# A change to a kernel

A Trainium2 kernel in raw Bass. Each change is traced through the code before it is run; then its result is given, and at the end why.

## The inputs

From the reference program:

~~~python
D_MODEL = 1024
BATCH = 1
SEQ = 512
DEPTH = 2
N_HEADS = 16
N_KV_HEADS = 2
HEAD_DIM = 64
GROUP = N_HEADS // N_KV_HEADS
ROT_DIM = HEAD_DIM // 4
ROPE_THETA = 500000.0
WINDOW = 128
BLOCK = 128
CONV_CH = D_MODEL // 2
CONV_WIDTH = 31
D_FF = -(-(8 * D_MODEL) // (3 * 256)) * 256
EPS = 1e-6
Q_W = N_HEADS * HEAD_DIM
KV_W = N_KV_HEADS * HEAD_DIM
IN_W = Q_W + 2 * KV_W + 2 * CONV_CH + 2 * D_MODEL
SPLITS = tuple(int(s) for s in np.cumsum([Q_W, KV_W, KV_W, CONV_CH, CONV_CH, D_MODEL])[:])
DEPTH_2 = 1
EXPAND = 2
D_MIX = EXPAND * D_MODEL
D_SSD = D_MIX // 2
D_SB = D_MIX - D_SSD
N_SSD_HEADS = D_SSD // HEAD_DIM
N_SB_HEADS = D_SB // HEAD_DIM
SSD_GROUPS = 2
SSD_STATE = 128
CONV_WIDTH_2 = 4
D_CONV = D_SSD + 2 * SSD_GROUPS * SSD_STATE
SSD_CHUNK = 128
SB_BLOCK = 128
D_FF_2 = -(-8 * D_MODEL // (3 * 256)) * 256
N_MOD = 6
IN_SPLITS = [int(s) for s in np.cumsum([D_SSD, D_CONV, N_SSD_HEADS, D_SB, D_SB])]
D_IN_PROJ = IN_SPLITS[-1] + D_SB
def setup_inputs(seed=0):
    out = dict(first_inputs(seed))
    for name, value in second_inputs(seed + 1).items():
        if name != "x":
            out[name + "_2"] = value
    return out
def setup_inputs(seed=0):
    import zlib
    import numpy as np
    out = dict(_drawn_inputs(seed))
    spreads = {}
    factors = {'norm_mix': 4.391,
     'q_norm': 8.0,
     'k_norm': 8.0,
     'sinks': 8.0,
     'conv_b': 2.93,
     'conv_ln_g': 5.027,
     'conv_ln_b': 5.571,
     'norm_ffn': 2.827,
     'b_ada_2': 5.878,
     'norm1_w_2': 8.0,
     'conv_b_2': 64.0,
     'd_skip_2': 200.0,
     'ssd_norm_w_2': 173.07,
     'q_norm_w_2': 80.627,
     'k_norm_w_2': 86.918,
     'norm2_w_2': 22.727}
    for name, (base, spread) in spreads.items():
        noise = np.random.default_rng([zlib.crc32(name.encode()), seed]).standard_normal(out[name].shape)
        drawn = base * np.exp(spread * noise) if base else spread * noise
        out[name] = __import__('jax').numpy.asarray(drawn.astype(out[name].dtype))
    for name, factor in factors.items():
        out[name] = (out[name] * factor).astype(out[name].dtype)
    return out
~~~

## The kernel

This version passes the check below. Parts that the changes do not touch are left out, as marked.

~~~python
import concourse.bass as bass
from concourse import mybir
from contextlib import ExitStack
F32, F32R, BF16, I32 = mybir.dt.float32, mybir.dt.float32r, mybir.dt.bfloat16, mybir.dt.int32
ACT, ALU = mybir.ActivationFunctionType, mybir.AluOpType
AX = mybir.AxisListType
P, T, D = 128, 512, 1024
KT = D // P
BLK = T // P
DEPTH = 2
HD, NH = 64, 16
FT = 22
# ... lines 13 to 15 left out
RW, RR = 4, 2
C_U, C_K, C_Q, C_V, C_GATE, C_CO, C_WO, C_GU, C_DN = 0, 8, 9, 17, 18, 34, 38, 46, 90
C_LAYER = 112
B_DT, B_XBC, B_Z, B_V, B_Q, B_K, B_WO, B_GU, B_DN = 0, 1, 13, 21, 29, 37, 45, 61, 105
# ... lines 20 to 22 left out
    at, out = 0, {}
# ... lines 24 to 36 left out
def build(nc, x_t, stream, ada, params, consts, masks, out_t):
    ctx = ExitStack()
    with ctx:
        def sb(name, shape, dt=F32, on=ctx):
            return on.enter_context(nc.sbuf_tensor(name, shape, dt))
        def stage(name):
            return ctx.enter_context(nc.semaphore(name))
# ... lines 44 to 47 left out
        with ExitStack() as region:
            soft_hi, soft_lo = sb("soft_hi", [P, 2, 1280], F32R, region), sb("soft_lo", [P, 2, 1280], F32R, region)
            weight = sb("weight", [P, 2, 1280], F32, region)
            later_sum, earlier_sum, all_sum = (sb(n, [P, P], F32R, region) for n in ("later_sum", "earlier_sum", "all_sum"))
        hh, hl = sb("hh", [P, KT, T], F32R), sb("hl", [P, KT, T], F32R)
        raw = sb("raw", [P, RR, D])
# ... lines 54 to 69 left out
        with ExitStack() as region:
# ... lines 71 to 73 left out
            prob_t = sb("prob_t", [P, 2, 2, 4, P], F32, region)
# ... lines 75 to 119 left out
        bank = ctx.enter_context(nc.psum_tensor("bank", [P, 8, T], F32))
        flat = bank[:, :, :].rearrange("p a t -> p (a t)")
        tmp_flat = tmp[:, :, :].rearrange("p a t -> p (a t)")
        mod_part = tmp_flat[:, 4 * T:4 * T + 96]
        SB_AT, SB_ALL, SB_FIRST = {0: 0, 1: 512, 2: 896, 3: 1152}, 1280, 896
        SB_BANK = [{j: (3 * e + min(j, 2)) * T + (2 * P if j == 3 else 0) for j in range(BLK)} for e in range(2)]
        part_at = [slice(SB_FIRST, SB_ALL), slice(0, SB_FIRST)]
        part_cols = [SB_ALL - SB_FIRST, SB_FIRST]
# ... lines 128 to 131 left out
        logit = [[flat[:, SB_BANK[e][2]:SB_BANK[e][2] + part_cols[0]], flat[:, SB_BANK[e][0]:SB_BANK[e][0] + part_cols[1]]] for e in range(2)]
# ... lines 133 to 135 left out
        raw_in = [stage(f"raw_in{i}") for i in range(RR)]
# ... lines 137 to 149 left out
        turned, turned_out, kept_out, pv_ready, pv_out = (stage(n) for n in ("turned", "turned_out", "kept_out", "pv_ready", "pv_out"))
# ... lines 151 to 170 left out
        logit_ready, abs_ready, log_exp, log1p_ready, soft_ready, cum_ready, weight_ready, o_ready, oh_ready, ol_ready = (
            stage(n) for n in ("logit_ready", "abs_ready", "log_exp", "log1p_ready", "soft_ready", "cum_ready", "weight_ready", "o_ready", "oh_ready", "ol_ready"))
        tap_ready, tap_added = stage("tap_ready"), stage("tap_added")
        y_summed, square_split = stage("y_summed"), stage("square_split")
        quads_out, quads_turned = stage("quads_out"), stage("quads_turned")
        mean_out, var_out, gated = stage("mean_out"), stage("var_out"), stage("gated")
        co_ready, co_out = stage("co_ready"), stage("co_out")
        conv_summed, ln_summed = stage("conv_summed"), stage("ln_summed")
        square_sums = stage("square_sums")
        sum_ready = stage("sum_ready")
        down_ready = stage("down_ready")
# ... lines 182 to 187 stand in the diff
        def par_l(l, name, j=0, n=1):
            at = l * LAYER_COLS + LAYER_PARAMS[name][0] + j
            return par[:, at:at + n]
        def par_m(name, j=0, n=1, rows=P):
            at = DEPTH * LAYER_COLS + MIX_PARAMS[name][0] + j
            return par[0:rows, at:at + n]
        def cst_of(name):
            at, n = CONSTS[name]
# ... lines 196 to 200 left out
        SQ_MIX, SQ_QK, SQ_LN, SQ_FFN, SQ_LAYER = 0, 8, 17, 21, 29
        M_U, M_K, M_KNORM, M_V, M_VT, M_GU, M_LAYER = 0, 8, 12, 18, 19, 21, 65
        M_Q = [9, 10, 11, 13, 14, 15, 16, 17]
        R_AT, R_ROWS = 48, 32
        TURN_AT = [C_Q + 4, C_GATE + 1]
        STEP_AT, TURN_AHEAD_OF = C_GATE + 2, C_GATE + 4
        R_TILES = [[KT, 0, 1, 2], [3, 4, 5, 6], [7]]
        R_BATCH = {t: (b, i) for b, tiles in enumerate(R_TILES) for i, t in enumerate(tiles)}
# ... lines 209 to 214 stand in the diff
        QUAD_SUMS = 5
        CB, MB, SB, RB = C_BLOCK2, DEPTH * M_LAYER, DEPTH * SQ_LAYER, ROOTS * DEPTH
        M_DT, M_XBC, M_Z, M_SQ, M_OUT = 0, 1, 13, 21, 37
        S_NORM1, S_SSD, S_HEADS, S_NORM2 = 0, 8, 16, 32
        N1, N2 = 2 * DEPTH, 2 * DEPTH + 1
        XN = 16 * DEPTH
        SSD_EARLY, SSD_STEP = 14, 6
        TAPS_U, TAPS_Q = [3, 4, 4, 4, 4, 5], [6, 6, 7, 8, 8, 7, 8, 7]
# ... lines 223 to 229 left out
        def piece(t, p, e):
            return 4 * t + 2 * p + e
        def ssd_blocks(t):
            return range(SSD_EARLY, 24) if t == 0 else range(SSD_STEP * t + 18, min(SSD_STEP * t + 24, KT * KT))
        def ssd_tile_after(t, i):
            n = ssd_blocks(t)[i] + 1
            return n // KT - 1 if n % KT == 0 else None
# ... lines 237 to 240 left out
        within = [[tmp[:, 2, :], tmp[:, 3, :]], [cos, sin]]
# ... lines 242 to 251 left out
        half_cols = [slice(0, T // 2), slice(T // 2, T)]
# ... lines 253 to 263 left out
        def rotary(t, first, n):
            at = slice(R_AT + first, R_AT + first + n)
            return k[at, :] if t == KT else q[at, t, :]
        def group(g):
            return g % 4, g // 4
        def kept_before(l, g):
            return 12 * l + g - (g + 3) // 4
        def score_block(g, w):
# ... lines 272 to 277 stand in the diff
        block = ctx.enter_context(nc.Block())
        @block.sync
        def _(sp):
            sp.dma_start(raw[:, 0, :], stream[0]).then_inc(raw_in[0], 16)
            sp.dma_start(par[:, 0:KT], params[:, 0:KT]).then_inc(norm_in, 16)
            sp.dma_start(raw[:, 1, :], stream[1]).then_inc(raw_in[1], 16)
            for s in range(RR):
                sp.wait_ge(lo_ready, s + 1)
                sp.dma_start(raw[:, s, :], stream[RR + s]).then_inc(raw_in[s], 16)
# ... lines 287 to 291 left out
            def refill(c):
                sp.wait_ge(lo_ready, c - RR + 1)
                sp.dma_start(raw[:, c % RR, :], stream[c]).then_inc(raw_in[c % RR], 16)
            def refills(first, end):
                passes = (end - first) // RR
                with sp.Fori(0, passes) as i:
                    for s in range(RR):
                        sp.wait_ge(lo_ready, i * RR + (first + s - RR + 1))
                        sp.dma_start(raw[:, (first + s) % RR, :], stream[bass.ds(i * RR + (first + s), 1)].rearrange("a p n -> p (a n)")).then_inc(raw_in[(first + s) % RR], 16)
                for c in range(first + passes * RR, end):
# ... lines 302 to 315 left out
            done = 2 * RR
            for l in range(DEPTH):
                c0 = l * C_LAYER
                ahead = RW + RR
# ... lines 320 to 338 left out
        def _(pool):
            def rest(c, slot, raw_slot):
                pool.wait_ge(hi_ready, c + 1)
                nc.gpsimd.tensor_tensor(wl[:, slot, :], raw[:, raw_slot, :], wh[:, slot, :].bitcast(F32),
                                        ALU.subtract).then_inc(lo_ready, 1)
            def rests(first, end):
                passes = (end - first) // RW
                with pool.Fori(0, passes) as i:
                    for s in range(RW):
                        rest(i * RW + (first + s), (first + s) % RW, (first + s) % RR)
                for c in range(first + passes * RW, end):
                    rest(c, c % RW, c % RR)
# ... lines 351 to 365 left out
            def step_values(l):
                pool.wait_ge(lin_free, M_LAYER * l + M_VT + 2)
                nc.gpsimd.tensor_tensor(v_step[:, 1:BLK, :], v[:, 1:BLK, :], v[:, 0:BLK - 1, :], ALU.subtract).then_inc(v_stepped, 1)
            done = 2
            pool.wait_ge(lo_ready, 2)
            for l in range(DEPTH):
# ... lines 372 to 374 left out
                for i in range(C_U + 2, C_GATE + 16):
# ... lines 376 to 378 left out
                    rest(c + RW, (c + RW) % RW, (c + RW) % RR)
# ... lines 380 to 403 left out
            for t in range(KT):
# ... lines 405 to 407 left out
                rest(c, c % RW, c % RR)
# ... lines 409 to 412 left out
            for i in range(16):
                square_rest(i)
                c = q0 + RW + i
                rest(c, c % RW, c % RR)
                if i + 4 < KT:
                    ssd_rest(i + 4)
            pairs_from = CB + B_WO + 1 + RW
            rest(q0 + RW + 16, (q0 + RW + 16) % RW, (q0 + RW + 16) % RR)
            def soft_rest(t, p, e):
                pool.wait_ge(soft_ready, piece(t, p, e) + 1)
                nc.gpsimd.tensor_tensor(soft_lo[:, e, part_at[p]], soft[e][:, part_at[p]], soft_hi[:, e, part_at[p]].bitcast(F32), ALU.subtract).then_inc(soft_split, 1)
            def join_third(t, e):
                pool.wait_ge(third_ready, 2 * t + e + 1)
                at = log1p[e][:, SB_AT[2] + P:SB_AT[2] + 2 * P]
                nc.gpsimd.tensor_tensor(at, at, soft[e][:, SB_AT[3]:SB_AT[3] + P], ALU.add).then_inc(third_joined, 1)
            def join_second(t, e):
                pool.wait_ge(log1p_ready, piece(t, 1, e) + 1)
                pool.wait_ge(soft_ready, piece(t, 0, e) + 1)
                at = log1p[e][:, SB_AT[1] + P:SB_AT[1] + 3 * P]
                nc.gpsimd.tensor_tensor(at, at, soft[e][:, SB_AT[2]:SB_AT[2] + 2 * P], ALU.add).then_inc(second_joined, 1)
            def later_keys_rest(t):
                for e in range(2):
# ... lines 435 to 441 stand in the diff
                    join_second(t, e)
                for e in range(2):
# ... lines 444 to 453 stand in the diff
            links = [0]
            def link(instruction):
                links[0] += 1
                instruction.then_inc(act_linked, 1)
                act.wait_ge(act_linked, links[0])
            af = nc.scalar.activation
            n_chunks = N_CHUNKS
            def round_chunk(c, wait_used=True):
                if isinstance(c, int) and c >= n_chunks:
                    return
                return round_slot(c, c % RW, c % RR, 16 * (c // RR + 1), wait_used)
            def round_slot(c, slot, raw_slot, landed, wait_used=True):
# ... lines 466 to 468 left out
                af(wh[:, slot, :], raw[:, raw_slot, :], ACT.Copy).then_inc(hi_ready, 1)
            def square(item, src):
                if item >= 2:
                    act.wait_ge(sq_used, item - 1)
                af(tmp[:, item % 2, :], src, ACT.Square).then_inc(sq_ready, 1)
            def root_of(item, dst, src, mean):
                act.wait_ge(sq_used, item)
                af(dst, src, ACT.Sqrt, bias=eps[0:src.shape[0], :], scale=mean).then_inc(root_ready, 1)
# ... lines 477 to 481 left out
            def first_gained(t):
                act.wait_ge(x_in[t // 2], 16)
                af(hh[:, t, :], x[:, t, :], ACT.Copy, scale=par_l(0, "norm_mix", t)).then_inc(hh_ready, 1)
# ... lines 485 to 503 left out
            for l in range(DEPTH):
                c0, m0, s0 = l * C_LAYER, l * M_LAYER, l * SQ_LAYER
                if l:
                    for t in range(KT):
                        act.wait_ge(x_new, 16 * l - 8 + t + 1)
                        af(hh[:, t, :], x[:, t, :], ACT.Copy, scale=par_l(l, "norm_mix", t)).then_inc(hh_ready, 1)
# ... lines 510 to 515 left out
                def products(i):
                    n = PRODUCTS_AT.get(i, 0)
                    for j in range(multiplied[0], multiplied[0] + n):
# ... lines 519 to 522 left out
                        else:
                            if j > 4:
                                act.wait_ge(tap_added, N_ADDS * l + j - 4)
                            af(th[:, 0, 4 + (j - 1) % 4, :], glu[:, 1, j:j + T], ACT.Copy, scale=w).then_inc(tap_ready, 1)
# ... lines 527 to 548 left out
                for t in range(KT):
# ... lines 550 to 553 left out
                    af(q[:, t, :], bank[:, M_Q[t] % 4, :], ACT.Copy, scale=par_l(l, "qk_gain", 1 + t)).then_inc(lin_free, 1)
# ... lines 555 to 559 left out
                af(tmp[:, QUAD_SUMS, :], bank[:, 4, :], ACT.Copy).then_inc(quads_out, 1)
# ... lines 561 to 578 left out
                def exps(g):
# ... lines 580 to 584 left out
                    for i in range(4):
                        at = n * NH + 2 * (2 * j + i % 2) + i // 2
                        af(prob[:, g % 2, i, :], folded[:, i, :], ACT.Exp,
                           bias=neg_max[:, g % 2, i:i + 1], scale=q_scale[:, at:at + 1], accum_out=den[:, g % 2, i:i + 1])
                    act.wait_ge(max_ready, 2 * (16 * l + g) + 2)
                    af(sink_exp[:, g % 2, :], sink_arg[:, g % 2, :], ACT.Exp).then_inc(exp_ready, 1)
                def merged_hi(m):
                    act.wait_ge(merged, KT * l + m + 1)
                    af(mh[:, m, :], tmp[:, 4 + m % 2, :], ACT.Copy, scale=0.5).then_inc(mh_ready, 1)
                def after_out(i):
                    act.wait_ge(used, c0 + C_CO + i + 1)
                    round_chunk(c0 + C_CO + i + RW)
                exps(0)
                exps(1)
                gate(2)
                def probs_out(g):
                    act.wait_ge(turned, 16 * l + g + 1)
                    if g >= 2:
                        act.wait_ge(pv_ready, 16 * l + g - 1)
# ... lines 604 to 612 stand in the diff
                        for t in (0, 1) if g == LN_NORM + 1 else (2, 3):
                            act.wait_ge(conv_normed, CT * l + t + 1)
                            af(conv[:, t, :], conv[:, t, :], ACT.Identity, bias=par_l(l, "ln_b", t), scale=par_l(l, "ln_g", t)).then_inc(conv_scaled, 1)
                    if g in (LN_TANH, LN_TANH + 1):
                        for t in (0, 1) if g == LN_TANH else (2, 3):
                            act.wait_ge(conv_scaled, CT * l + t + 1)
                            af(tmp[:, LN_TMP[t], :], conv[:, t, :], ACT.Tanh, scale=0.5).then_inc(conv_tanh, 1)
                    if g == 0:
                        gate(3)
                    if g + AHEAD < 16:
                        exps(g + AHEAD)
                    if g == 0:
                        products(C_GATE + 2)
                    if g == LN_MEAN:
                        for t in range(CT):
                            act.wait_ge(centred, CT * l + (t + 1 if t < 3 else CT))
                            af(tmp[:, LN_TMP[t], :], conv[:, t, :], ACT.Square).then_inc(sq_ready, 1)
                    if g == LN_HI:
                        for t in range(CT):
                            act.wait_ge(silu_ready, CT * l + t + 1)
# ... lines 633 to 639 stand in the diff
                probs_out(13)
                exps(15)
                attention_out(13)
                merged_hi(0)
                after_out(0)
                probs_out(14)
                merged_hi(1)
                merged_hi(2)
                after_out(1)
                attention_out(14)
# ... lines 650 to 655 left out
                attention_out(15)
                merged_hi(6)
                merged_hi(7)
                for t in range(KT):
# ... lines 660 to 663 left out
                    af(hh[:, t, :], x[:, t, :], ACT.Copy, scale=par_l(l, "norm_ffn", t)).then_inc(hh_ready, 1)
# ... lines 665 to 668 left out
                with act.Fori(0, FT // 2) as i:
                    for p in range(2):
# ... lines 671 to 673 left out
                        round_slot(i * 4 + (cg + 2 * p + RW), s, s % RR, i * 32 + 16 * ((cg + 2 * p + RW) // RR + 1))
                        act.wait_ge(ffn_act, i * 2 + (pg + p + 1))
                        af(ah[:, bass.ts(i * 2 + p, T)], tmp[:, 4 + p, :], ACT.Copy).then_inc(ah_ready, 1)
                        s = (cg + 2 * p + 1) % RW
                        round_slot(i * 4 + (cg + 2 * p + 1 + RW), s, s % RR, i * 32 + 16 * ((cg + 2 * p + 1 + RW) // RR + 1))
# ... lines 679 to 691 left out
            def norm1_gain(t):
                af(norm1_gained[:, t, :], x[:, t, :], ACT.Copy, scale=mod_gain[:, 0, t:t + 1]).then_inc(gained, 1)
# ... lines 694 to 698 left out
            for t in range(6):
                act.wait_ge(x_new, XN - 8 + t + 1)
                norm1_square(t, slice(0, T)).then_inc(sq_ready, 1)
# ... lines 702 to 707 left out
            for u in range(2 * KT):
                h, t = u // KT, u % KT
                act.wait_ge(xn_ready, u + 1)
                af(hh[:, t, half_cols[h]], norm1_shift[u % 4], ACT.Copy).then_inc(hh_ready, 1)
# ... lines 712 to 721 left out
            af(neg_a[:, :], par_m("a_log"), ACT.Exp).then_inc(neg_a_ready, 1)
# ... lines 723 to 725 left out
            for i in range(XT + 1):
                act.wait_ge(used, CB + B_DT + i + 1)
                round_chunk(CB + B_DT + i + RW)
                if i == 3:
                    act.wait_ge(lin_free, MB + M_DT + 1)
                    link(af(acs_t[:, :], dt_t[:, :], ACT.Abs))
                    link(af(acs_t[:, :], acs_t[:, :], ACT.Exp, scale=-1.0))
                    af(acs_t[:, :], acs_t[:, :], ACT.Ln, bias=1.0).then_inc(dt_log, 1)
                if i == 11:
                    act.wait_ge(end_diff, 1)
                    af(whole[:, :, :].rearrange("p a b -> p (a b)"), bank[:, 7, END_AT:END_AT + BLK * NH], ACT.Exp)
                    af(to_end[:, :, :], to_end[:, :, :], ACT.Exp).then_inc(end_exp, 1)
# ... lines 738 to 741 left out
            def exp_within(t):
                for e in range(2):
                    act.wait_ge(run_diff, 2 * t + e + 1)
                    af(within[t % 2][e], within[t % 2][e], ACT.Exp).then_inc(diff_exp, 1)
            def exp_across(t):
                act.wait_ge(run_diff, 2 * t + 2)
                for e in range(2):
                    af(bank[:, e, :], bank[:, e, :], ACT.Exp).then_inc(run_exp, 1)
# ... lines 750 to 757 left out
            for t in range(KT):
# ... lines 759 to 765 left out
                if t == 0:
                    for g in range(2):
                        act.wait_ge(bn_turned, g + 1)
                        af(bn[:, g, :, :].rearrange("p a b -> p (a b)"), bank[:, 4 + g, :], ACT.Copy).then_inc(bn_out, 1)
            def copy_v(t):
# ... lines 771 to 773 left out
                af(v_tmp[t % 2][:, :], bank[:, V_BANK[t % 2], :], ACT.Copy).then_inc(v2_copied, 1)
                round_chunk(CB + B_V + t + RW)
            def put_v(t):
                act.wait_ge(v2_turned, t + 1)
                for b in range(BLK):
                    last = af(v2[:, b, t * P:t * P + P], bank[:, 7, b * P:b * P + P], ACT.Copy, scale=rstd_col[:, b:b + 1])
# ... lines 780 to 792 left out
            def head_square(i):
                item, src = SB + S_HEADS + i, q2[:, i, :] if i < 8 else k2[:, i - 8, :]
                act.wait_ge(lin_free, MB + M_SQ + i + 1)
                act.wait_ge(sq_used, item - 1)
                af(square_hi[:, i % 2, :], src, ACT.Square)
                af(tmp[:, item % 2, :], src, ACT.Square).then_inc(sq_ready, 1)
                act.wait_ge(used, CB + B_Q + i + 1)
                round_chunk(CB + B_Q + i + RW)
            for t in range(KT):
# ... lines 802 to 806 left out
                af(sh_[:, t, :], z[:, t, :], ACT.Copy).then_inc(ssdh_ready, 1)
# ... lines 808 to 818 left out
            def heads_out(t):
                act.wait_ge(o_ready, t + 1)
                af(oh[:, t, :], bank[:, 7, :], ACT.Copy).then_inc(oh_ready, 1)
            act.preload_act_table_set("natural_log_exp_and_others")
            def log_of(t, p):
                for heads in [(0,), (1,)] if p else [(0, 1)]:
                    for e in heads:
                        act.wait_ge(abs_ready, piece(t, p, e) + 1)
                        af(log1p[e][:, part_at[p]], log1p[e][:, part_at[p]], ACT.Exp, scale=-1.0).then_inc(log_exp, 1)
                    for e in heads:
                        act.wait_ge(log_exp, piece(t, p, e) + 1)
                        af(log1p[e][:, part_at[p]], log1p[e][:, part_at[p]], ACT.Ln, bias=1.0).then_inc(log1p_ready, 1)
# ... lines 831 to 837 stand in the diff
                if t:
                    act.wait_ge(o_ready, t)
                weights(t, 0)
                if t:
                    heads_out(t - 1)
                if t + 1 < PAIRS:
                    log_of(t + 1, 0)
                weights(t, 1)
                for i in range(len(ssd_blocks(t))):
                    m = ssd_tile_after(t, i)
                    if m is not None:
# ... lines 849 to 853 left out
            def gain_of(t):
                af(x_gained[:, t, :], x[:, t, :], ACT.Copy, scale=mod_gain[:, 1, t:t + 1]).then_inc(gained, 1)
# ... lines 856 to 869 left out
            for u in range(2 * KT):
                h, t = u // KT, u % KT
                act.wait_ge(xn_ready, 2 * KT + u + 1)
                af(hh[:, t, half_cols[h]], tmp[:, 2 + u % 4, half_cols[h]], ACT.Copy).then_inc(hh_ready, 1)
# ... lines 874 to 883 left out
            with act.Fori(0, FT // 2) as i:
                for p in range(2):
                    s = (cg + 2 * p) % RW
                    round_slot(i * 4 + (cg + 2 * p + RW), (cg + 2 * p) % RW, (cg + 2 * p) % RR, i * 32 + 16 * ((cg + 2 * p + RW) // RR + 1))
                    act.wait_ge(lin_free, i * 4 + (MG2 + 2 * p + 1))
                    af(tmp[:, 2 + p, :], tmp[:, 2 + p, :], ACT.Silu).then_inc(ffn_silu, 1)
                    round_slot(i * 4 + (cg + 2 * p + 1 + RW), (cg + 2 * p + 1) % RW, (cg + 2 * p + 1) % RR, i * 32 + 16 * ((cg + 2 * p + 1 + RW) // RR + 1))
                    act.wait_ge(ffn_act, i * 2 + (pg + p + 1))
                    af(ah[:, bass.ts(i * 2 + p, T)], tmp[:, 4 + p, :], ACT.Copy).then_inc(ah_ready, 1)
# ... lines 893 to 895 left out
        def _(dve):
# ... lines 897 to 903 left out
            def invert(dst, src):
                roots[0] += 1
                dve.wait_ge(root_ready, roots[0])
                nc.vector.reciprocal(dst, src).then_inc(rstd_ready, 1)
# ... lines 908 to 926 left out
            for l in range(DEPTH):
# ... lines 928 to 1053 left out
                def keep_own(g):
# ... lines 1055 to 1057 left out
                    if g >= 2:
                        dve.wait_ge(pv_ready, 16 * l + g - 1)
                    tt(prob_t[:, g % 2, 1, :, :], bank[:, turned_bank, :].rearrange("p (a b) -> p a b", a=4),
# ... lines 1061 to 1093 left out
                for g in range(CO_FROM):
# ... lines 1095 to 1098 left out
                    elif g < CO_FROM:
                        maxima(g + AHEAD)
# ... lines 1101 to 1115 left out
                    if g < CO_FROM:
# ... lines 1117 to 1127 left out
                        if g == LN_REST:
                            maxima(g + AHEAD)
                        if g in (4, 8, 12):
                            dve.wait_ge(pv_out, 16 * l + g)
# ... lines 1132 to 1135 left out
                        normalise(g + AHEAD)
# ... lines 1137 to 1168 left out
                dve.wait_ge(pv_out, 16 * l + 16)
# ... lines 1170 to 1217 left out
                for quarter in range(4):
                    at = slice(32 * quarter, 32 * quarter + 32)
# ... lines 1220 to 1352 left out
            def run_differences(t):
# ... lines 1354 to 1356 left out
                for e in range(2):
                    h, dst = 2 * t + e, within[t % 2][e]
# ... lines 1359 to 1371 left out
            def decayed_scores(t):
                for e in range(2):
                    dve.wait_ge(diff_exp, 2 * t + e + 1)
                    tt(within[t % 2][e], within[t % 2][e], cb[:, t // 4, :], ALU.mult).then_inc(within_ready, 1)
# ... lines 1376 to 1423 left out
            nc.vector.tensor_copy(later_sum[:, :], minus_later)
            tt(earlier_sum[:, :], minus_ones, minus_later, ALU.subtract)
            nc.vector.tensor_copy(all_sum[:, :], minus_ones).then_inc(sums_ready, 1)
            def absolute(t, p, e):
                dve.wait_ge(logit_ready, piece(t, p, e) + 1)
                ts(log1p[e][:, part_at[p]].bitcast(I32), logit[e][p].bitcast(I32), 0x7FFFFFFF, None, ALU.bitwise_and).then_inc(abs_ready, 1)
            def third_softplus(t, e):
                dve.wait_ge(log1p_ready, piece(t, 0, e) + 1)
                at, from_ = slice(SB_AT[3], SB_AT[3] + P), SB_BANK[e][3]
                stt(soft[e][:, at], flat[:, from_:from_ + P], 0.0, log1p[e][:, at], ALU.max, ALU.add).then_inc(third_ready, 1)
            def later_softplus(t, e):
                dve.wait_ge(third_joined, 2 * t + e + 1)
                if t:
                    dve.wait_ge(cum_ready, piece(t - 1, 1, e) + 1)
                at, from_ = slice(SB_AT[2], SB_AT[2] + 2 * P), SB_BANK[e][2]
                stt(soft_hi[:, e, part_at[0]], logit[e][0], 0.0, log1p[e][:, part_at[0]], ALU.max, ALU.add)
                stt(soft[e][:, at], flat[:, from_:from_ + 2 * P], 0.0, log1p[e][:, at], ALU.max, ALU.add).then_inc(soft_ready, 1)
            def first_softplus(t, e):
                dve.wait_ge(second_joined, 2 * t + e + 1)
                stt(soft_hi[:, e, part_at[1]], logit[e][1], 0.0, log1p[e][:, part_at[1]], ALU.max, ALU.add)
                stt(soft[e][:, part_at[1]], logit[e][1], 0.0, log1p[e][:, part_at[1]], ALU.max, ALU.add).then_inc(soft_ready, 1)
            def heads_out(t):
                dve.wait_ge(oh_ready, t + 1)
                tt(ol[:, t, :], bank[:, 7, :], oh[:, t, :].bitcast(F32), ALU.subtract).then_inc(ol_ready, 1)
            def add_ssd_after(t, i):
                if ssd_tile_after(t, i) is not None:
                    add_ssd(ssd_tile_after(t, i))
            for e in range(2):
                absolute(0, 0, e)
            for e in range(2):
                third_softplus(0, e)
# ... lines 1455 to 1465 stand in the diff
                first_softplus(t, 1)
                if len(ssd_blocks(t)) > 4:
                    add_ssd_after(t, len(ssd_blocks(t)) - 1)
                if t + 1 < PAIRS:
                    for e in range(2):
                        absolute(t + 1, 0, e)
                    for e in range(2):
                        third_softplus(t + 1, e)
# ... lines 1474 to 1535 left out
        def _(pe):
            mm = nc.tensor.matmul
            def three(dst, slot, blk, xh, xl, start, stop):
                w = slice(blk * P, blk * P + P)
# ... lines 1540 to 1587 left out
            for l in range(DEPTH):
                c0, m0, s0 = l * C_LAYER, l * M_LAYER, l * SQ_LAYER
                def lin(c, m, before=lambda kk: None):
                    if m >= 4:
                        pe.wait_ge(lin_free, m0 + m - 3)
                    elif l:
# ... lines 1594 to 1602 left out
                def quad_sums(b):
# ... lines 1604 to 1606 left out
                    for j in range(QUAD):
                        mm(bank[32 * j:32 * j + 32, 4, :], halves[:, 30 - 2 * b:62 - 2 * b], tmp[:, QUAD_TMP[j], :],
                           start=b == 0, stop=b == 1, skip_group_check=True).then_inc(sq_used, 1)
# ... lines 1610 to 1683 left out
                def scores(g):
                    n, j = group(g)
                    lo, b = (P if n == 0 else 0), 2 * (g % 2)
                    if g in (0, 4, 12):
                        b_rows = (0, 4, 12).index(g)
                        pe.wait_ge(rows_back[b_rows], 16 * len(R_TILES[b_rows]) * (l + 1))
                    if g == 0:
                        pe.wait_ge(consts_ready, 1)
                        pe.wait_ge(lin_free, m0 + M_VT + 1)
                        pe.wait_ge(gate_free, 16 * l + 1)
                    if g >= 2:
                        pe.wait_ge(exp_ready, 16 * l + g - 1)
                    for i in range(2):
                        c = i * 2 * P
                        for kv in range(2):
                            half = slice(HD * kv, HD * kv + HD)
                            if n == 0:
                                last = mm(bank[:, b + kv, c + lo:c + 2 * P], q[half, 2 * j + i, 0:P],
                                          k[half, 0:P], start=i == 0, stop=True, skip_group_check=True)
                                continue
                            for first in (0, P // 2):
                                last = mm(bank[first:first + P // 2, b + kv, c + first:c + first + KEYS], q[half, 2 * j + i, n * P + first:n * P + first + P // 2],
                                          k[half, (n - 1) * P + first:(n - 1) * P + first + KEYS], start=i == 0, stop=True, skip_group_check=True)
                    last.then_inc(scores_ready, 1)
                def out(m, b):
# ... lines 1709 to 1712 left out
                    elif m == 1:
                        pe.wait_ge(exp_ready, 16 * l + 15)
                    elif m < KT - 2:
                        pe.wait_ge(co_out, KT * l + m - 1)
                    for kk in range(CT):
                        if m == 0:
                            pe.wait_ge(cl_ready, CT * l + kk + 1)
                        last = three(bank[:, b, :], c % RW, (m % 2) * CT + kk, ch[:, kk, :], cl[:, kk, :], kk == 0, kk == CT - 1)
                    last.then_inc(used if m % 2 else co_ready, 1)
                def values(g):
# ... lines 1723 to 1732 stand in the diff
                        if g == 1:
# ... lines 1734 to 1740 stand in the diff
                scores(1)
                pe.wait_ge(conv_ready, (CT - 1) * l + 2)
                tile(c0 + C_GATE + 2, (c0 + C_GATE + 2) % RW, 6, hh, hl)
                pe.wait_ge(root_ready, ROOTS * l + 3)
# ... lines 1745 to 1754 stand in the diff
                    if g == 0:
                        pe.wait_ge(gate_free, 16 * l + EARLY_GATES)
                        pe.wait_ge(conv_ready, (CT - 1) * (l + 1))
                    if g >= 1:
                        pe.wait_ge(turned_out, 16 * l + g)
                    if g >= 1:
                        pe.wait_ge(kept_out, kept_before(l, g))
                    for i in range(4):
# ... lines 1763 to 1788 left out
                values(15)
# ... lines 1790 to 1835 left out
            def last_two(m, first, width):
                ends = []
                for kk in (FT - 2, FT - 1):
                    at = slice(kk * T + first, kk * T + first + width)
                    slot, w, dst = (cd + kk) % RW, slice(m * P, m * P + P), bank[:, m, first:first + width]
                    mm(dst, wh[:, slot, w], ah[:, at], start=False, stop=first > 0, skip_group_check=first > 0)
                    mm(dst, wh[:, slot, w], al[:, at], start=False, stop=first > 0, skip_group_check=first > 0)
                    ends.append(mm(dst, wl[:, slot, w], ah[:, at], start=False, stop=first > 0 or kk == FT - 1, skip_group_check=first > 0))
# ... lines 1844 to 1867 left out
            def first_blocks(c, banks, rounded, rests):
                at, w = half_cols[0], slice(0, P)
# ... lines 1870 to 1888 left out
            for i in range(2, XT + 1):
                if i == 7:
                    pe.wait_ge(dt_ready, 1)
                    for w, src in enumerate((dt_t[0:NH, :], acs_t[0:NH, :])):
                        for b in range(BLK):
                            last = turn(bank[:, 7, (w * BLK + b) * NH:(w * BLK + b + 1) * NH], src[:, b * P:b * P + P], ident[0:NH, 0:NH])
# ... lines 1895 to 1928 left out
            for t in range(KT):
                if t == 1:
# ... lines 1931 to 1936 left out
                    for g in range(2):
                        for b in range(BLK):
                            at = slice(b * P, b * P + P)
# ... lines 1940 to 1975 left out
            halves_of = [slice(0, HD), slice(HD, P)]
            for t in range(KT):
# ... lines 1978 to 1991 left out
                for b in range(BLK):
                    at = slice(b * P, b * P + P)
                    for e, half in enumerate(halves_of):
                        mm(bank[half, 2 + t % 2, at], xg[:, b, t * P + e * HD:t * P + e * HD + HD], within[t % 2][e][:, at],
                           start=b == 0, stop=b == 0, skip_group_check=True)
                pe.wait_ge(across_ready, 2 * t + 2)
                for b in range(1, BLK):
                    at = slice(b * P, b * P + P)
                    for e, half in enumerate(halves_of):
                        last = mm(bank[half, 2 + t % 2, at], carried[:, b - 1, t * P + e * HD:t * P + e * HD + HD], across[e][:, at],
                                  start=False, stop=True, skip_group_check=True)
# ... lines 2003 to 2042 left out
                if kk == KT - 1:
                    last.then_inc(used, 1)
            for n in range(6):
                ssd_block(n)
            head_squares(15)
            for n in range(6, SSD_EARLY):
                ssd_block(n)
            def logits(t, p):
# ... lines 2051 to 2059 stand in the diff
                        mm(flat[:, at:at + n], k2[half, t, j * P:j * P + P], q2[half, t, j * P:T], start=j != 3, stop=False, skip_group_check=True)
                for e in range(2):
                    for j in part_keys[p]:
                        at = SB_BANK[e][j]
                        last = mm(flat[:, at:at + P], ident_bf[:, :], diag_mask[:, :], start=False, stop=True, skip_group_check=True)
                    last.then_inc(logit_ready, 1)
            def heads_block(t, kk):
                c = CB + B_WO + KT + t
# ... lines 2068 to 2073 left out
                if kk == KT - 1:
                    last.then_inc(used, 1)
            def later_sums(t, p, e, beside=lambda: None):
                def within(j, src):
                    at, n = SB_BANK[e][j], T - j * P
                    return mm(flat[:, at:at + n], later_sum[:, :], src[:, SB_AT[j]:SB_AT[j] + n], start=False, stop=True, skip_group_check=True)
                def after(j, weights, src):
                    i = j + 1
# ... lines 2082 to 2089 stand in the diff
                    within(1, src)
                    after(1, earlier_sum, src)
                    return after(0, all_sum, src)
                sums = first_keys if p else last_keys
                pe.wait_ge(soft_ready, piece(t, p, e) + 1)
                sums(soft_hi[:, e, :])
                beside()
                pe.wait_ge(soft_split, piece(t, p, e) + 1)
                sums(soft_lo[:, e, :]).then_inc(cum_ready, 1)
            def values(t):
                pe.wait_ge(weight_ready, 4 * t + 4)
                if t:
                    pe.wait_ge(ol_ready, t)
                else:
                    pe.wait_ge(ssd_added, 2)
                for j in range(BLK):
                    for e, half in enumerate(halves_of):
                        at = SB_AT[j]
                        last = mm(bank[half, 7, j * P:T], v2[:, j, t * P + e * HD:t * P + e * HD + HD], weight[:, e, at:at + T - j * P],
                                  start=j == 0, stop=j == 3)
                last.then_inc(o_ready, 1)
            logits(0, 0)
            ssd_block(ssd_blocks(0)[0])
            ssd_block(ssd_blocks(0)[1])
            for t in range(PAIRS):
                blocks = ssd_blocks(t)
                ahead = ssd_blocks(t + 1)[0:2] if t + 1 < PAIRS else []
# ... lines 2117 to 2120 left out
                if t:
                    values(t - 1)
# ... lines 2123 to 2128 left out
                if t + 1 < PAIRS:
                    logits(t + 1, 0)
                    beside = 0 if ssd_tile_after(t, len(blocks) - 1) is not None else 1
# ... lines 2132 to 2143 left out
            values(PAIRS - 1)
# ... lines 2145 to 2197 left out
def arrange(inputs):
# ... lines 2199 to 2211 left out
    chunks, cols = [], []
    for l in range(DEPTH):
        w = f["w_in"][l]
        at = np.cumsum([0, NH * HD, P, P, CT * P, CT * P, D, D])
# ... lines 2216 to 2222 left out
        cols += [col(f["norm_mix"][l]), col(f["norm_ffn"][l]), two(f["k_norm"][l])[turned], np.repeat(two(f["q_norm"][l])[turned], 8, axis=1),
# ... lines 2224 to 2227 left out
    at = np.cumsum([0, D, XT * P, NH, D, D, D])
# ... lines 2229 to 2234 left out
    cols += [col(f["c_2"][0]), col(f["b_ada_2"][0]), col(f["norm1_w_2"][0]), col(f["norm2_w_2"][0]),
# ... lines 2236 to 2239 left out
    par = np.concatenate(cols, axis=1)
# ... lines 2241 to 2257 left out
    for at in range(0, P, 16):
# ... lines 2259 to 2284 left out
~~~

## The check

Each version is built for the chip and then run in the instruction-level simulator with its race detector on. The run must end, and the outputs must be finite and agree with the reference within bounds. A version can fail by a data race, a semaphore race, a deadlock, NaN or inf, wrong values, a read of memory that it has not written, or a refusal by the build. The simulator fills memory that was never written with NaN and refuses most reads of bytes that still belong to an earlier tile.

## Change 1, to the kernel above

~~~diff
--- before.py
+++ after.py
@@ -182,6 +182,7 @@
         soft_split, sums_ready = stage("soft_split"), stage("sums_ready")
         third_ready, third_joined, second_joined = stage("third_ready"), stage("third_joined"), stage("second_joined")
         v2_copied = stage("v2_copied")
+        second_weighed = stage("second_weighed")
         half_ready, x_half = stage("half_ready"), stage("x_half")
         down_half, x_down_half, z_ready = stage("down_half"), stage("x_down_half"), stage("z_ready")
         ssd_added = stage("ssd_added")
@@ -209,6 +210,7 @@
         EARLY_GATES, AHEAD = 2, 2
         KEYS = P + P // 2
         CO_FROM = 13
+        TWOS_FROM, TWOS_END = 2, 12
         ROOTS = 5
         QUAD = 4
         QUAD_TMP = [3, 4, 5, 0]
@@ -272,6 +274,8 @@
             b = 2 * (g % 2)
             return bank[:, b:b + 2, :].rearrange("p a (c w d) -> p (a c) w d", c=2, w=2)[:, :, w, :]
         turned_bank = 5
+        def pv_cols(g):
+            return slice((g % 2) * 2 * P, (g % 2) * 2 * P + 2 * P)
         def gate_bank(g):
             return 4 if g % 2 else 6
         v_step = v_t[:, :].rearrange("p (a b) -> p a b", a=BLK)
@@ -435,7 +439,7 @@
                     join_third(t, e)
                 for e in range(2):
                     soft_rest(t, 0, e)
-            c = pairs_from
+            c, owed = pairs_from, 0
             later_keys_rest(0)
             for t in range(PAIRS):
                 for e in range(2):
@@ -444,10 +448,10 @@
                     soft_rest(t, 1, e)
                 if t + 1 < PAIRS:
                     later_keys_rest(t + 1)
-                for i in range(len(ssd_blocks(t))):
-                    if ssd_tile_after(t, i) is not None:
-                        rest(c, c % RW, c % RR)
-                        c += 1
+                owed += len([i for i in range(len(ssd_blocks(t))) if ssd_tile_after(t, i) is not None])
+                if owed:
+                    rest(c, c % RW, c % RR)
+                    c, owed = c + 1, owed - 1
             rests(c, N_CHUNKS)
         @block.scalar
         def _(act):
@@ -604,9 +608,10 @@
                     af(prob_t[:, g % 2, 0, :, :], bank[:, turned_bank, :].rearrange("p (a b) -> p a b", a=4), ACT.Copy).then_inc(turned_out, 1)
                 def attention_out(g):
                     n, j = group(g)
-                    act.wait_ge(pv_ready, 16 * l + g + 1)
+                    first_of_two = g % 2 == 0 and TWOS_FROM <= g < TWOS_END
+                    act.wait_ge(pv_ready, 16 * l + g + (2 if first_of_two else 1))
                     af(q[:, 2 * j:2 * j + 2, n * P:n * P + P],
-                       bank[:, 7, 0:2 * P].rearrange("p (a b) -> p a b", a=2), ACT.Copy).then_inc(pv_out, 1)
+                       bank[:, 7, pv_cols(g)].rearrange("p (a b) -> p a b", a=2), ACT.Copy).then_inc(pv_out, 1)
                 for g in range(CO_FROM):
                     probs_out(g)
                     if g in (LN_NORM + 1, LN_NORM + 2):
@@ -633,7 +638,11 @@
                             af(ch[:, t, :], conv[:, t, :], ACT.Copy, scale=0.5).then_inc(ch_ready, 1)
                     if g:
                         gate(g + 3)
-                    attention_out(g)
+                    if g % 2 and g >= TWOS_FROM:
+                        attention_out(g - 1)
+                        attention_out(g)
+                    if g < TWOS_FROM or g >= TWOS_END:
+                        attention_out(g)
                     if g == LN_VAR:
                         act.wait_ge(var_out, l + 1)
                         af(root[:, :], tmp[:, 5, :], ACT.Sqrt).then_inc(root_ready, 1)
@@ -831,7 +840,12 @@
             def weights(t, p):
                 for e in range(2):
                     act.wait_ge(cum_ready, piece(t, p, e) + 1)
-                    af(weight[:, e, part_at[p]], logit[e][p], ACT.Exp).then_inc(weight_ready, 1)
+                    if p and e:
+                        second, bank_of = slice(SB_AT[1], SB_FIRST), SB_BANK[e][1]
+                        af(weight[:, e, second], flat[:, bank_of:bank_of + SB_FIRST - SB_AT[1]], ACT.Exp).then_inc(second_weighed, 1)
+                        af(weight[:, e, 0:T], flat[:, SB_BANK[e][0]:SB_BANK[e][0] + T], ACT.Exp).then_inc(weight_ready, 1)
+                    else:
+                        af(weight[:, e, part_at[p]], logit[e][p], ACT.Exp).then_inc(weight_ready, 1)
             log_of(0, 0)
             for t in range(PAIRS):
                 log_of(t, 1)
@@ -1455,11 +1469,14 @@
             for e in range(2):
                 later_softplus(0, e)
             for t in range(PAIRS):
-                add_ssd_after(t, 1)
+                if t:
+                    add_ssd_after(t, 1)
                 absolute(t, 1, 0)
                 if t + 1 < PAIRS:
                     add_ssd_after(t, 3)
                 absolute(t, 1, 1)
+                if t == 0:
+                    add_ssd_after(t, 1)
                 if t + 1 == PAIRS:
                     add_ssd_after(t, 3)
                 first_softplus(t, 0)
@@ -1723,10 +1740,12 @@
                     n, j = group(g)
                     pe.wait_ge(turned_out, 16 * l + g + 1)
                     if g >= 1:
-                        pe.wait_ge(pv_out, 16 * l + g)
+                        second_of_two = g % 2 and TWOS_FROM < g < TWOS_END
+                        pe.wait_ge(pv_out, 16 * l + (g - 1 if second_of_two else g))
+                    cols = pv_cols(g)
                     for kv in range(2):
                         half = slice(HD * kv, HD * kv + HD)
-                        last = mm(bank[half, 7, 0:2 * P], v[:, max(n - 1, 0), half], prob_t[:, g % 2, 0, 2 * kv:2 * kv + 2, :].rearrange("p a b -> p (a b)"),
+                        last = mm(bank[half, 7, cols], v[:, max(n - 1, 0), half], prob_t[:, g % 2, 0, 2 * kv:2 * kv + 2, :].rearrange("p a b -> p (a b)"),
                                   start=True, stop=n == 0)
                     if n:
                         pe.wait_ge(kept_out, kept_before(l, g + 1))
@@ -1734,7 +1753,7 @@
                             pe.wait_ge(v_stepped, l + 1)
                         for kv in range(2):
                             half = slice(HD * kv, HD * kv + HD)
-                            last = mm(bank[half, 7, 0:2 * P], v_step[:, n, half], prob_t[:, g % 2, 1, 2 * kv:2 * kv + 2, :].rearrange("p a b -> p (a b)"),
+                            last = mm(bank[half, 7, cols], v_step[:, n, half], prob_t[:, g % 2, 1, 2 * kv:2 * kv + 2, :].rearrange("p a b -> p (a b)"),
                                       start=False, stop=True)
                     last.then_inc(pv_ready, 1)
                 scores(0)
@@ -1745,10 +1764,21 @@
                 tile(c0 + C_GATE + 3, (c0 + C_GATE + 3) % RW, 4, hh, hl)
                 for g in range(16):
                     n, j = group(g)
-                    if g + AHEAD < 16:
-                        scores(g + AHEAD)
-                    if g:
-                        values(g - 1)
+                    if TWOS_FROM <= g < TWOS_END:
+                        if g % 2 == 0:
+                            if g > TWOS_FROM:
+                                values(g - 2)
+                            values(g - 1)
+                            scores(g + AHEAD)
+                            scores(g + 1 + AHEAD)
+                    else:
+                        if g == TWOS_END:
+                            values(g - 2)
+                            values(g - 1)
+                        if g + AHEAD < 16:
+                            scores(g + AHEAD)
+                        if g and g != TWOS_END:
+                            values(g - 1)
                     if g > CO_FROM:
                         out(2 * (g - CO_FROM), 6)
                     pe.wait_ge(probs_ready, 16 * l + g + 1)
@@ -2051,9 +2081,14 @@
                 if t == 0:
                     pe.wait_ge(qk2_normed, 16)
                     pe.wait_ge(lin_free, MB + M_OUT)
+                elif p:
+                    pe.wait_ge(weight_ready, piece(t - 1, p, 0) + 1)
+                    pe.wait_ge(second_weighed, t)
                 else:
                     pe.wait_ge(weight_ready, piece(t - 1, p, 1) + 1)
                 for j in part_keys[p]:
+                    if t and j == 0:
+                        pe.wait_ge(weight_ready, piece(t - 1, p, 1) + 1)
                     n = T - j * P
                     for e, half in enumerate(halves_of):
                         at = SB_BANK[e][j]
@@ -2082,8 +2117,8 @@
                     at, n = SB_BANK[e][j] + P, T - i * P
                     return mm(flat[:, at:at + n], weights[:, :], src[:, SB_AT[i]:SB_AT[i] + n], start=False, stop=True, skip_group_check=True)
                 def last_keys(src):
-                    within(2, src)
-                    within(3, src)
+                    at, n = SB_BANK[e][2], part_cols[0]
+                    mm(flat[:, at:at + n], later_sum[:, :], src[:, part_at[0]], start=False, stop=True, skip_group_check=True)
                     return after(2, earlier_sum, src)
                 def first_keys(src):
                     within(0, src)
~~~

### Trace

1. The hunks in order.
 - `second_weighed`: a new semaphore.
 - `TWOS_FROM, TWOS_END = 2, 12`: constants.
 - `pv_cols(g)`: columns 0:256 or 256:512 of bank 7.
 - GpSimd: at most one `rest` per pair, carried in `owed`.
 - `attention_out`: even g in 2..10 waits for one more `pv_ready` and reads bank 7 by `pv_cols`.
 - Scalar loop: those outputs run in twos at odd g.
 - `weights`: the p=1, e=1 Exp becomes two instructions.
 - Vector: `add_ssd_after(0, 1)` moves behind `absolute(0, 1, 1)`.
 - `values`: new columns and a looser `pv_out` wait.
 - Tensor loop: `scores` and `values` run in twos.
 - `logits`: split waits.
 - `last_keys`: two matmuls become one.

2. Tensor order by hand.
 - g=0: scores(2). g=1: scores(3), values(0).
 - g=2: values(1), scores(4), scores(5). g=3: none.
 - g=4: values(2), values(3), scores(6), scores(7), and so on to g=10: values(8), values(9), scores(12), scores(13). g=11: none.
 - g=12: values(10), values(11), scores(14). g=13: scores(15), values(12).
 - g=14: values(13). g=15: values(14). Then values(15).
 Every index occurs once and in ascending order, so the `scores_ready` and `pv_ready` counts keep their meaning.
 Scalar order: 0, 1, then (2,3) at g=3 up to (10,11) at g=11, 12 at g=12, and 13 to 15 in the tail. Each occurs once.

3. Can bank 7 be written while it is read? The Trainium skill's PSUM page forbids two engines in one bank and quadrant even at disjoint columns, so the new halves alone do not protect it.
 - values(2) waits `pv_out` ≥ 2, so outputs 0 and 1 are done. values(3) has `second_of_two` true and waits ≥ 2 as well.
 - attention_out(2) waits `pv_ready` ≥ 16l+4, after values(3). attention_out(3) waits 4.
 - values(4) waits `pv_out` ≥ 4.
 - values(1) waits ≥ 1 and attention_out(1) waits `pv_ready` ≥ 2. values(12) waits 12, and attention_out(12) waits 13.
 The extra count in `(2 if first_of_two else 1)` keeps the read of the first half away from the writing of the second.

4. values(3) uses `start=True`, which clears the bits of the whole bank in its quadrants. Does values(2) lose anything? Both of its passes, `v` and `v_step`, are issued before values(3), and matmuls complete in program order. The same page says only bits are cleared and data stays. values(2) is not added to afterwards, so its sums stand.

5. Do the waits of the paired order close a cycle? scores(5) at g=2 needs `exp_ready` ≥ 4, exps(3). That stands in Scalar iteration 1 before attention_out(1), and needs scores(3) from Tensor g=1.
 Before it, attention_out(0) needs values(0), also g=1. probs_out(1) needs turn 1, also g=1.
 Middle trip g=6: values(4) and values(5) need `turned_out` ≥ 5 and 6 (Scalar iterations 4 and 5) and `pv_out` ≥ 4 (iteration 3, after values(3) at Tensor g=4). scores(9) needs exps(7), iteration 5, whose scores(7) ran at g=4.
 Last trip g=12: values(11) needs `pv_out` ≥ 10 from iteration 9, and scores(14) needs exps(12) from iteration 10. No cycle on the printed lines.

6. Buffers of two: probs_out(4) waits `pv_ready` ≥ 3 and overwrites what values(2) read. values(2) is at the head of Tensor g=4 and turn 4 comes later in that trip. probs_out(5) waits 4, values(3), same place. `keep_own` carries the same wait.
 On Vector, `pv_out` ≥ 4, 8, 12 at g=4, 8, 12 needs Scalar's odd trips 3, 7, 11, fed by values at the head of Tensor trips 4, 8, 12. values(3) needs `kept_before(l, 4)` = 12l+3, the keeps of groups 1 to 3. The call sites of `keep_own`, the gate tiles and the layer-norm steps are left out. The turn at g already waits `kept_before(l, g)`, so the keep of g−1 cannot wait on that turn.

7. Could attention_out overwrite q before a score reads it? Group g writes tiles 2j, 2j+1 at block n, which scores(g) reads for that group alone, and scores(g) precedes values(g). The row waits at g = 0, 4, 12 stay inside `scores` with the ascending order. Closed.

8. GpSimd. Tiles closed per pair: t=0 gives two (n=16, 24), t=1 none, t=2, 3, 4 one each (32, 40, 48), t=5 none, t=6 and 7 one each (56, 64). `owed` carries one from t=0 to t=1 and ends at 0 with c advanced by 7, so `rests(c, N_CHUNKS)` starts where it did.
 The delayed chunk is B_WO+6, first wanted at tile 6, whose blocks start at n=48, the first of `ssd_blocks(5)`. Its `lo_ready` also releases raw for B_WO+8, which Scalar rounds behind a later tile (t=3), while the delayed rest comes in t=1. No starvation.

9. `weights` split. Part 1 is 0:896 from flat 1536:2432 for e=1. The new pieces are weight 512:896 from flat 2048:2432 (bank 4) and weight 0:512 from 1536:2048 (bank 3). Widths agree, 384 and 512.
 `weight_ready` still rises once per piece. Does values(t) see 512:896 with only `weight_ready` ≥ 4t+4? That increment belongs to the later instruction on ScalarE, which the skill's PSUM page calls strict FIFO. The earlier write is covered.

10. `logits(t, 1)`, t ≥ 1: `weight_ready` ≥ 4t−1 means e=0 is entirely read, banks 0 and 1. `second_weighed` ≥ t means bank 4 is read. j=1 writes banks 1 and 4 only. For j=0, bank 3 needs `weight_ready` ≥ 4t, which `if t and j == 0` asks before either head. The order in `part_keys[1]` is left out; either order is safe, since j=0 carries its own wait. Part 0 keeps its old wait. Scalar's second Exp reads bank 3 alone, so it shares no bank with the early j=1 writes.

11. `last_keys`. Source 896:1280, 384 columns, covers key block 2 (256) and block 3 (128). Destination is `SB_BANK[e][2]` columns 0:384; block 3 stands at +256. Both used the same `later_sum`, and 384 is below 512. The products and accumulation are identical.

12. Vector at t=0: add_ssd(1) now follows both `absolute(0, 1, e)`, which need logits(0, 1). Would Tensor need add_ssd(1) before issuing logits(0, 1)? `logits` at t=0 waits only `qk2_normed` and `lin_free`, already met by logits(0, 0). Its place, lines 2117 to 2120, is left out. values(0) waits `ssd_added` ≥ 2 before bank 7, but is issued in trip t=1. An ssd block of tile 2 put before logits(0, 1) and waiting on add_ssd(1) would be a deadlock; the printed lines do not show one.

13. Weighing: no fault was found. The riskiest access is values(3) beside attention_out(2) in bank 7, closed by `act.wait_ge(pv_ready, 16 * l + g + (2 if first_of_two else 1))` together with the `pv_out` wait of values(4). The remaining risk is a hang through an unprinted ordering, chiefly step 12. The forecast is that the version passes.

Verdict before the run: it passes the check (chance of passing: 86 in 100).

### Result

The version passed the check. It also gave the right result on a Trainium2 chip.

## Why change 1 passed

A near version failed with a data race:

~~~text
PsumBankConflict: PSUM bank conflict (core 0): Activation READ(bank) and the earlier PE WRITE(bank) both use PSUM bank 7, partitions 0-31, and nothing orders them: the earlier instruction is PE instruction #715 and engine Activation is only synchronized with PE instructions through #712.
Prior Instruction I-7717 :  PE Matmult wait:S[kept_out]>=3 out=[dt.float32@bank_set+3840:[[4096, 64], [1, 256]]] in=[dt.float32@prob_t_set+1536:[[2048, 128], [1, 256]], dt.float32@v_t_set+384:[[512, 128], [1, 64]]] start_tensor_calc=False stop_tensor_calc=True tile_size=(128, 64) tile_position=(0, 0) 
[cut]
~~~

From that version to this one (the hunks that bear on the fault; 7 others are left out):

~~~diff
--- before.py
+++ after.py
@@ -608,5 +609,6 @@
                 def attention_out(g):
                     n, j = group(g)
-                    act.wait_ge(pv_ready, 16 * l + g + 1)
+                    first_of_two = g % 2 == 0 and TWOS_FROM <= g < TWOS_END
+                    act.wait_ge(pv_ready, 16 * l + g + (2 if first_of_two else 1))
                     af(q[:, 2 * j:2 * j + 2, n * P:n * P + P],
                        bank[:, 7, pv_cols(g)].rearrange("p (a b) -> p a b", a=2), ACT.Copy).then_inc(pv_out, 1)
@@ -1730,6 +1740,7 @@
                     n, j = group(g)
                     pe.wait_ge(turned_out, 16 * l + g + 1)
-                    if g >= 2:
-                        pe.wait_ge(pv_out, 16 * l + g - 1)
+                    if g >= 1:
+                        second_of_two = g % 2 and TWOS_FROM < g < TWOS_END
+                        pe.wait_ge(pv_out, 16 * l + (g - 1 if second_of_two else g))
                     cols = pv_cols(g)
                     for kv in range(2):
~~~

The easiest place to break is PSUM bank 7. `pv_cols(g)` gives neighbouring groups different halves, yet both halves lie in one bank and the same quadrants, and the Trainium skill's PSUM page forbids two engines there at once even at disjoint columns.

Two waits keep it right. `act.wait_ge(pv_ready, 16 * l + g + (2 if first_of_two else 1))` holds the copy of an even group from 2 to 10 until the odd group's matmuls are done. `pe.wait_ge(pv_out, 16 * l + (g - 1 if second_of_two else g))` holds the next pair's matmuls until both copies have ended.

The near version had `g + 1` in the first and, for g >= 2, `g - 1` in the second, so values(g) could run beside the copy of group g-1. Its message shows an Activation read against a PE write in bank 7. The write starts at 3840, which is 7·512+256, the odd half, with `kept_out` >= 3. For l = 0 that is `kept_before(0, 4)`, so the writer is values(3). The reader is likely attention_out(2), which waited only for `pv_ready` >= 3; the cut message does not print it.

The trace in hindsight. The forecast was right. Step 3 decided it: it took bank 7 as shared despite the separate halves and found both waits, with the counts 4 for attention_out(2) and `pv_out` >= 4 for values(4), which recount correctly.

Steps 6 and 12 rested partly on left-out lines: the `keep_own` call sites and lines 2117 to 2120. Step 10 holds in either order of `part_keys[1]`. The pass settles for the simulator the doubt of step 12 about a deadlock round the moved `add_ssd_after(t, 1)`, and the doubt of steps 5 and 6 about unprinted waits. The statement gives a right result on the chip too.

To carry over. When a change splits a PSUM bank into column halves so that a matmul engine and a reader can alternate, check that the waits still keep the two engines apart over the whole bank and quadrant, in both directions: reader after the last write of the pair, and next write after the last read.
